# A change to a kernel

A Trainium2 kernel in raw Bass. Each change is traced through the code before it is run; then its result is given, and at the end why.

## The inputs

From the reference program:

~~~python
D_MODEL = 2048
BATCH = 1
SEQ = 512
DEPTH = 1
CHUNK = 64
D_MIX = D_MODEL
SB_HEADS = 8
SB_HEAD_DIM = 128
D_SB = SB_HEADS * SB_HEAD_DIM
POOL_WINDOWS = (2, 4, 8, 16)
POOL_GROUPS = len(POOL_WINDOWS)
D_POOL = D_MIX - D_SB
POOL_GROUP = D_POOL // POOL_GROUPS
D_IN = 4 * D_SB + 2 * D_POOL
Q_BLOCK = 128
EPS = 1e-6
kernel_name = "hybrid_stickbreak_pool_block"
_drawn_inputs = setup_inputs
def setup_inputs(seed: int = 0) -> dict:
    key = jax.random.key(seed)
    ks = jax.random.split(key, 8)
    x = jax.random.normal(ks[0], (BATCH, SEQ, D_MODEL), jnp.float32)
    pre_norm_gain = 1.0 + 0.05 * jax.random.normal(ks[1], (DEPTH, D_MODEL), jnp.float32)
    w_in = jax.random.normal(ks[2], (DEPTH, D_MODEL, D_IN), jnp.float32) * D_MODEL ** -0.5
    w_pool = jax.random.normal(ks[3], (DEPTH, POOL_GROUPS, POOL_GROUP, POOL_GROUP), jnp.float32) * POOL_GROUP ** -0.5
    pool_scale = 1.0 + 0.1 * jax.random.normal(ks[4], (DEPTH, D_POOL), jnp.float32)
    w_out = jax.random.normal(ks[5], (DEPTH, D_MIX, D_MODEL), jnp.float32) * D_MIX ** -0.5
    post_norm_gain = 1.0 + 0.05 * jax.random.normal(ks[6], (DEPTH, D_MODEL), jnp.float32)
    return {"x": x, "pre_norm_gain": pre_norm_gain, "w_in": w_in, "w_pool": w_pool,
            "pool_scale": pool_scale, "w_out": w_out, "post_norm_gain": post_norm_gain}
def setup_inputs(seed=0):
    import zlib
    import numpy as np
    out = dict(_drawn_inputs(seed))
    spreads = {}
    factors = {}
    for name, (base, spread) in spreads.items():
        noise = np.random.default_rng([zlib.crc32(name.encode()), seed]).standard_normal(out[name].shape)
        drawn = base * np.exp(spread * noise) if base else spread * noise
        out[name] = __import__('jax').numpy.asarray(drawn.astype(out[name].dtype))
    for name, factor in factors.items():
        out[name] = (out[name] * factor).astype(out[name].dtype)
    return out
~~~

## The kernel

This version passes the check below. Parts that the changes do not touch are left out, as marked.

~~~python
from contextlib import ExitStack
import concourse.bass as bass
from concourse import mybir
F32 = mybir.dt.float32
F32R = mybir.dt.float32r
ACT = mybir.ActivationFunctionType
ALU = mybir.AluOpType
AX_X = mybir.AxisListType.X
P = 128
BANK = 512
SEQ = 512
D = 2048
KT = D // P
HEADS = 8
HD = 128
D_SB = HEADS * HD
GROUPS = 4
WINDOWS = (2, 4, 8, 16)
MAX_WINDOW = WINDOWS[-1]
TT = SEQ // P
CHUNK = 2048
KC = CHUNK // BANK
KK = KT // KC
PER_HEAD = 5
HEAD_CHUNKS = PER_HEAD * HEADS
OUT_CHUNKS = (D // BANK) * KK
SCALE = float(HD) ** -0.5
EPS = 1e-6
WIDTH = [SEQ - P * b for b in range(TT)]
START = [0, BANK, 2 * BANK, BANK + WIDTH[1]]
TRI_COLS = sum(WIDTH)
PRODUCTS = 7
A11, R1, S2, S4, S3, A12, A22 = range(PRODUCTS)
HALF = SEQ // 2
KH = KT // 2
OPERAND = KH * SEQ
QUARTER = KH * P
UNITS = HEAD_CHUNKS // 2
UNIT_KINDS = PER_HEAD
LAST_UNIT = UNITS - 1
V_STEPS = KT
V_ORDER = [k + half for k in range(KH) for half in (0, KH)]
STEPS = V_STEPS + PRODUCTS * UNITS
RAW_SLOTS = 7
HI_SLOTS = 3
X_SLOTS = 4
ROLE = [[3, 2, 0, 5, 4, 6, 1]]
# ... lines 48 to 50 left out
OUT_KK = (0, 2, 3, 1)
MIX_ORDER = (0, 1, 2, 3, 8, 9, 10, 11, 12, 13, 4, 5, 6, 14, 15, 7)
OUT_HALVES = 2 * KK
OUT_SLOTS = 4
PAIRS = KH // 2
LATE = [("plain", q) for q in range(2 * PAIRS)]
LATE += [(p, q) for q in range(PAIRS) for p in (0, 1, 2, 6)]
LATE += [(3, 0)] + [(4, q) for q in range(PAIRS)] + [(3, q) for q in range(1, PAIRS)]
LATE += [(5, q) for q in range(PAIRS)]
LATE_STEPS = len(LATE)
LATE_SLOTS = 10
LATE_OF = {kind: t for t, kind in enumerate(LATE)}
FORM = 2 * PAIRS
ROW_ORDER = (2, 3, 0, 1)
TAIL_ROWS = (0, 1)
QUADRANT = 32
QUADRANTS = P // QUADRANT
def step_of(u, p):
    return V_STEPS + PRODUCTS * u + p
def half_slot(j):
    return ROLE[LAST_UNIT][j % RAW_SLOTS]
def late_slot(t):
    r = t % LATE_SLOTS
    return half_slot(r + 1) if r < RAW_SLOTS else r
def slot_turns():
    landed = [0] * LATE_SLOTS
    turn = {}
    def lands(key, slot):
        landed[slot] += 1
        turn[key] = 16 * landed[slot]
    for i in range(1, V_STEPS):
        lands(("v", i), i % RAW_SLOTS)
    for u in range(UNITS):
        for p in (1, 0, 4, 3, 5):
            lands((u, p), ROLE[u][p])
    for j in range(OUT_HALVES):
        lands(("half", j), half_slot(j))
    for t in range(LATE_STEPS + 2 * TT):
        lands(("late", t), late_slot(t))
    return turn
TURN = slot_turns()
def hybrid_layer(nc, xT, x, pre_gain, w_v, w_heads, w_pool, pool_scale, w_out, post_gain, out):
    with ExitStack() as ctx:
        def sb(name, shape, dt=F32, scope=ctx):
            return scope.enter_context(nc.sbuf_tensor(name, shape, dt))
        def sem(name):
            return ctx.enter_context(nc.semaphore(name))
# ... lines 98 to 101 left out
            x_rows = sb("x_rows", [P, TT * D], scope=early)
        a_ops = sb("a_ops", [P, PRODUCTS * OPERAND], F32R)
        mix = sb("mix", [P, KT * SEQ])
        with ExitStack() as heads:
            raw = sb("raw", [P, RAW_SLOTS * QUARTER], scope=heads)
        with ExitStack() as heads:
            raw_lo = sb("raw_lo", [P, RAW_SLOTS * QUARTER], F32R, heads)
# ... lines 109 to 126 left out
        out_rstd = sb("out_rstd", [P, TT])
# ... lines 128 to 176 left out
        ps = ctx.enter_context(nc.psum_tensor("ps", [P, 8 * BANK], F32))
        def bank(i):
            return ps[:, i * BANK:(i + 1) * BANK]
        scores = ps[:, 0:TRI_COLS]
        Y = 3
        ACC = 4
        POOL = 6
        V_BANK = ((ACC, ACC + 1, 2, 0), (1, Y, POOL, POOL + 1))
        def product_bank(g):
            return bank(ACC + g % 2)
        def rows_bank(dc, s):
            return bank((ACC if dc % 2 == 0 else 0) + s)
        FORM_BANK = {0: ACC, 5: ACC, 1: ACC + 2, 3: ACC + 2, 2: 0, 4: 0, 6: 2}
        def form_bank(p, i):
            return bank(FORM_BANK[p] + i)
# ... lines 192 to 196 left out
        raw_loaded = [sem(f"raw_loaded{i}") for i in range(LATE_SLOTS)]
# ... lines 198 to 278 left out
        late_hi_done = sem("late_hi_done")
        late_split = sem("late_split")
        late_done = sem("late_done")
        late_summed = sem("late_summed")
        late_t1 = [sem(f"late_t1_{q}") for q in range(PAIRS)]
        late_t3 = [sem(f"late_t3_{q}") for q in range(PAIRS)]
        kept = sem("kept")
        joined = sem("joined")
        c11_done = sem("c11_done")
        POOL_CONSTS = 4
        def turned_part(q):
            return sum1[q * QUADRANT:(q + 1) * QUADRANT, 0:P].rearrange("p (s t) -> p s t", s=TT)
        def rstd_part(to, q):
            return rstd_rows[to * QUADRANT:(to + 1) * QUADRANT, :].rearrange(
                "p (s q t) -> p s q t", s=TT, q=QUADRANTS)[:, :, q, :]
        FINAL_PIECES = 2
        def final_pieces(s):
            n = 2 * FINAL_PIECES if s == TAIL_ROWS[-1] else FINAL_PIECES
            return [(i * D // n, (i + 1) * D // n) for i in range(n)]
        def rows_part(s, a, b):
            at = (KH + 2 * s) * SEQ + a if a < D // 2 else 2 * s * SEQ + a - D // 2
            return mix[:, at:at + b - a]
        def rows_tile_of(s, dc):
            return rows_part(s, dc * BANK, (dc + 1) * BANK)
        def ss_at(s, dc):
            return 4 * s + (0, 1, 3, 2)[dc]
        FORM_TILES = ((2, 2), (2, 3), (3, 2), (3, 3), (0, 3), (1, 3), (0, 2), (1, 2))
        def rows_count(s, dc):
            return TT * dc + s + 1 if dc < 2 else 2 * TT + FORM_TILES.index((s, dc)) + 1
        def late_raw(t, lo=False):
            slot = late_slot(t)
            if slot < RAW_SLOTS:
                return raw_slot(raw_lo if lo else raw, slot)
            if slot < RAW_SLOTS + 2:
                return raw_slot(raw_more_lo if lo else raw_more, slot - RAW_SLOTS)
            return (raw_last_lo if lo else raw_last)[:, :]
        def out_weights_of(dc, q):
            a = q % 2 * QUARTER
            return w_out[KK * dc + q // 2][:, a:a + QUARTER]
        def late_base(t):
            kind, q = LATE[t]
            if kind == "plain":
                return out_weights_of(1, q)
            return out_weights_of(2 if kind in (0, 1, 5, 6) else 3, q if kind in (0, 1, 4) else PAIRS + q)
        OP_AT = {1: 4, 2: 5, 3: 6}
        def s_operand(lo, op, q):
            a = OP_AT[op] * OPERAND + 2 * q * SEQ
            return a_ops[:, a:a + 2 * SEQ].rearrange(
                "p (k t) -> p k t", k=2)[:, :, lo * HALF:(lo + 1) * HALF]
        def s3_operand(lo, q):
            a = 4 * q * SEQ
            return a_ops[:, a:a + 4 * SEQ].rearrange(
                "p (k t) -> p k t", k=2)[:, :, lo * SEQ + HALF:(lo + 1) * SEQ]
        def mix_pair(q, half, tok):
            k = half * KH + 2 * q
            return mix[:, k * SEQ:(k + 2) * SEQ].rearrange(
                "p (k t) -> p k t", k=2)[:, :, tok * HALF:(tok + 1) * HALF]
        def sum_pair(t):
            return t[:, :].rearrange("p (k t) -> p k t", k=2)
        def mix_tile(k):
            return mix[:, k * SEQ:(k + 1) * SEQ]
        def raw_slot(t, slot):
            return t[:, slot * QUARTER:(slot + 1) * QUARTER]
        def hi_slot(g):
            return w_hi[:, g % HI_SLOTS * QUARTER:(g % HI_SLOTS + 1) * QUARTER]
        def step_slot(g):
            if g < V_STEPS:
                return g % RAW_SLOTS
            return ROLE[(g - V_STEPS) // PRODUCTS][(g - V_STEPS) % PRODUCTS]
        def out_weights(lo, slot):
            if slot == OUT_SLOTS - 1:
                return (o_lo3 if lo else o_hi3)[:, :]
            a = (4 + slot) * OPERAND + lo * CHUNK
            return a_ops[:, a:a + CHUNK]
        def mix_part(k, lo):
            a = (2 * k + lo) * SEQ
            return a_ops[:, a:a + SEQ]
# ... lines 356 to 373 left out
        def p0_copy(u):
            return work[:, :] if u % UNIT_KINDS == 0 else unit_tiles(u)[0]
        def p2_copy(u):
            return cumsum[:, MAX_WINDOW:] if u % UNIT_KINDS == 0 else unit_tiles(u)[1]
        block = ctx.enter_context(nc.Block())
        @block.sync
        def _(sp):
            def load_x(i):
                k = V_ORDER[i]
                sp.dma_start(mix_tile(k), xT[:, k * SEQ:(k + 1) * SEQ]).then_inc(x_loaded[i], 16)
            def load_x_rows(s):
                sp.dma_start(x_rows[:, s * D:(s + 1) * D], x[s]).then_inc(x_rows_loaded[s], 16)
            def v_weights(i):
                k = V_ORDER[i]
                a = k % KC * BANK
                return w_v[k // KC:2 * KK:KK, :, a:a + BANK].rearrange("g p c -> p g c")
            def load_v(i):
                if i >= RAW_SLOTS:
                    sp.wait_ge(step_done, i - RAW_SLOTS + 1)
                slot = i % RAW_SLOTS
                sp.dma_start(raw_slot(raw, slot).rearrange("p (g c) -> p g c", g=2),
                             v_weights(i)).then_inc(raw_loaded[slot], 16)
# ... lines 396 to 413 left out
            def load_b(u, p):
                n1, n2 = unit_chunks(u)
                n = n1 if p in (0, 1, 5) else n2
                a = QUARTER if p in (3, 5) else 0
                slot = ROLE[u][p]
                sp.dma_start(raw_slot(raw, slot),
                             w_heads[n][:, a:a + QUARTER]).then_inc(raw_loaded[slot], 16)
            def load_wp(z):
                sp.dma_start(wp_raw[:, :], w_pool[z]).then_inc(wp_loaded, 16)
            for p, last in ((1, 9), (0, 10), (4, 11), (3, 12), (5, 13)):
                sp.wait_ge(step_done, last + 1)
                load_b(0, p)
            for u in range(LAST_UNIT):
                i, r = u // UNIT_KINDS, u % UNIT_KINDS
                if r == 3:
                    sp.wait_ge(y_done, 2 * i + 1)
                    load_wp(2 * i)
                for p, freed in ((1, 0), (0, 1), (4, 2), (3, 3), (5, 4)):
                    sp.wait_ge(step_done, step_of(u, freed) + 1)
                    if r == 3 and p == 3:
                        sp.wait_ge(pool_done, 2 * i + 1)
                        load_wp(2 * i + 1)
                    load_b(u + 1, p)
            def load_half(j):
                slot = half_slot(j)
                a = j % 2 * QUARTER
                sp.dma_start(raw_slot(raw, slot),
                             w_out[OUT_KK[j // 2]][:, a:a + QUARTER]).then_inc(raw_loaded[slot], 16)
            def load_late(t):
                if t < LATE_STEPS:
                    src = late_base(t)
                else:
                    n = t - LATE_STEPS
                    a = n % 2 * QUARTER
                    src = x[ROW_ORDER[n // 2]][:, a:a + QUARTER]
                sp.dma_start(late_raw(t), src).then_inc(raw_loaded[late_slot(t)], 16)
            for j in range(RAW_SLOTS):
                sp.wait_ge(step_done, step_of(LAST_UNIT, j) + 1)
                load_half(j)
            sp.wait_ge(o_split, 1)
            load_half(RAW_SLOTS)
            for t in range(RAW_SLOTS - 1):
                sp.wait_ge(o_split, t + 2)
                load_late(t)
            sp.wait_ge(o_split, OUT_HALVES)
            load_late(RAW_SLOTS - 1)
            sp.wait_ge(o_chunk_done, KK)
            sp.dma_start(post_gain_rows[:, :],
                         post_gain.partition_broadcast(P)).then_inc(rows_gain_loaded, 16)
            load_late(RAW_SLOTS)
            load_late(RAW_SLOTS + 1)
            sp.wait_ge(s_split, 3 * PAIRS)
            load_late(RAW_SLOTS + 2)
            for t in range(LATE_SLOTS, LATE_STEPS + 2 * TT):
                sp.wait_ge(late_done, t - LATE_SLOTS + 1)
                load_late(t)
            stored = 0
            for s in ROW_ORDER:
                for a, b in final_pieces(s):
                    stored += 1
                    sp.wait_ge(final_done, stored)
                    sp.dma_start(out[s][:, a:b], rows_part(s, a, b)).then_inc(out_stored, 16)
            sp.wait_ge(out_stored, 16 * stored)
        @block.scalar
        def _(act):
            act.dma_start(pre_gain_col[:, :], pre_gain).then_inc(gain_loaded, 16)
            act.preload_act_table_set("natural_log_exp_and_others")
            def x_hi_of(i):
                k = V_ORDER[i]
                act.wait_ge(x_loaded[i], 16)
                if i >= X_SLOTS:
                    act.wait_ge(step_done, i - X_SLOTS + 1)
                act.activation(x_hi[i % X_SLOTS][:, :], mix_tile(k), ACT.Copy,
                               scale=pre_gain_col[:, k:k + 1]).then_inc(x_hi_done, 1)
            def w_hi_of(g):
                u, p = (g - V_STEPS) // PRODUCTS, (g - V_STEPS) % PRODUCTS
                slot = step_slot(g)
                if g < V_STEPS:
                    act.wait_ge(raw_loaded[slot], TURN["v", g])
                elif p in (0, 3, 5):
                    act.wait_ge(raw_loaded[slot], TURN[u, p])
                elif p == 1:
                    act.wait_ge(t1_summed, 16 * (u + 1))
# ... lines 497 to 500 left out
                if g >= HI_SLOTS:
                    act.wait_ge(step_done, g - HI_SLOTS + 1)
                act.activation(hi_slot(g), raw_slot(raw, slot), ACT.Copy).then_inc(w_hi_done, 1)
            def square_of(s):
                rows = x_rows[:, s * D:(s + 1) * D]
                act.wait_ge(x_rows_loaded[s], 16)
                act.activation(rows, rows, ACT.Square, accum_out=ss_col[:, s:s + 1]).then_inc(squared, 1)
            def pairs(t, q, half, tok):
                k = half * KH + 2 * q
                return t[:, k * SEQ:(k + 2) * SEQ].rearrange(
                    "p (k t) -> p k t", k=2)[:, :, tok * HALF:(tok + 1) * HALF]
            def operand(lo, op, q):
                a = op * OPERAND + 2 * q * SEQ
                return a_ops[:, a:a + 2 * SEQ].rearrange(
                    "p (k t) -> p k t", k=2)[:, :, lo * HALF:(lo + 1) * HALF]
            def split3(t):
                return t.rearrange("p (k t) -> p k t", k=2)
# ... lines 518 to 599 left out
            def k_hi_of(h, u):
                act.wait_ge(folded, 3 * u + 2)
                act.activation(k_hi[:, :], k_raw[:, :], ACT.Copy).then_inc(qk_hi_done, 1)
            def q_hi_of(h, u):
                act.wait_ge(combined, 4 * u + 4)
                act.activation(q_hi[:, :], q_raw[:, :], ACT.Copy, scale=SCALE).then_inc(qk_hi_done, 1)
            def softplus_exp(h):
                act.wait_ge(scores_done, h + 1)
                act.activation(tri[:, :], scores, ACT.Abs).then_inc(z_abs, 1)
                act.wait_ge(z_abs, h + 1)
                act.activation(tri[:, :], tri[:, :], ACT.Exp, scale=-1.0).then_inc(z_exp, 1)
            def softplus_ln(h):
                act.wait_ge(z_exp, h + 1)
                act.activation(tri[:, :], tri[:, :], ACT.Ln, bias=1.0).then_inc(z_ln, 1)
            def softplus_hi_of(h):
                act.wait_ge(softplus_masked, 2 * h + 2)
                if h % 2 == 1:
                    act.wait_ge(pool_done, h + 1)
                act.activation(tri_hi[:, :], tri[:, :], ACT.Copy).then_inc(softplus_hi, 1)
            def weights_exp_of(h):
                act.wait_ge(logits_done, h + 1)
                act.activation(tri[:, :], scores, ACT.Exp).then_inc(weights_exp, 1)
            def weights_hi_of(h):
                act.wait_ge(weights_masked, 2 * h + 2)
                act.activation(tri_hi[:, :], tri[:, :], ACT.Copy).then_inc(weights_hi, 1)
            def v_hi_of(h):
                if h == 0:
                    act.wait_ge(v_drained, 2 * TT)
                else:
                    act.wait_ge(y_done, h)
                act.activation(v_hi[:, :], mix_tile(h), ACT.Copy).then_inc(v_hi_done, 1)
# ... lines 631 to 645 left out
            def gate_sigmoid(h, which):
                n = 2 * h + which
                act.wait_ge(gate_logsig, n + 1)
                act.activation(gate_work[:, :], gate_work[:, :], ACT.Exp).then_inc(gate_sig, 1)
            def mixed_hi_of(z):
                act.wait_ge(u_mixed, z + 1)
                act.activation(mixed_hi[:, :], work[:, :], ACT.Copy).then_inc(mixed_hi_done, 1)
            def wp_hi_of(z):
                act.wait_ge(wp_loaded, 16 * (z + 1))
                act.activation(wp_hi[:, :], wp_raw[:, :], ACT.Copy).then_inc(wp_hi_done, 1)
            def mix_hi_of(k):
                act.wait_ge(step_done, step_of(LAST_UNIT, k // 4) + 1)
                if k < HEADS:
                    act.wait_ge(y_free, k + 1)
                else:
                    act.wait_ge(pool_free, k - HEADS + 1)
                act.activation(mix_part(k, 0), mix_tile(k), ACT.Copy).then_inc(mix_hi_done, 1)
# ... lines 663 to 774 left out
            def s_hi_of(q, op):
                act.wait_ge(o_chunk_done, op)
                if op == 3:
                    act.wait_ge(s_summed, 3 * PAIRS + 2 * q + 2)
                    src = sum_pair(o_sum[q % 2])
                else:
                    act.wait_ge(s_summed, 3 * q + op)
                    src = sum_pair(o_sum[op - 1])
                act.activation(s_operand(0, op, q), src, ACT.Copy).then_inc(s_hi_done, 1)
            def s3_hi_of(q):
                act.wait_ge(late_done, PAIRS)
                act.wait_ge(s_summed, 3 * q + 3)
                act.activation(s3_operand(0, q), mix_pair(q, 0, 1), ACT.Copy).then_inc(s3_hi_done, 1)
            def late_hi_of(t):
                kind, q = LATE[t]
                if kind == 1:
                    act.wait_ge(late_t1[q], 16)
                elif kind == 4:
                    act.wait_ge(late_t3[q], 16)
                elif kind in (2, 6):
                    act.wait_ge(late_summed, 2 * q + (2, 6).index(kind) + 1)
                else:
                    act.wait_ge(raw_loaded[late_slot(t)], TURN["late", t])
                if t < HI_SLOTS:
                    act.wait_ge(step_done, STEPS)
                    if t == HI_SLOTS - 1:
                        act.wait_ge(s_split, 3 * PAIRS)
                else:
                    act.wait_ge(late_done, t - HI_SLOTS + 1)
                act.activation(hi_slot(t), late_raw(t), ACT.Copy).then_inc(late_hi_done, 1)
            def rows_square(s, dc):
                n = rows_count(s, dc)
                if dc == 0:
                    act.wait_ge(*((rows_done, s + 1) if s < TT - 1 else (o_chunk_done, KK)))
                    src = rows_bank(dc, s)
                elif dc == 1:
                    act.wait_ge(*((rows_done, TT + s) if s < TT - 1 else (late_done, FORM)))
                    src = rows_bank(dc, s)
                elif (s, dc) in ((0, 2), (1, 2)):
                    act.wait_ge(c11_done, s + 1)
                    src = form_bank(5, s)
                else:
                    act.wait_ge(joined, 6 + FORM_TILES.index((s, dc)) + 1)
                    src = rows_tile_of(s, dc)
                if n > 1:
                    act.wait_ge(rows_squared, n - 1)
                at = ss_at(s, dc)
                junk = work[:, :]
                if (s, dc) == (0, 3):
                    act.activation(junk, src, ACT.Square, scale=not_first[:, 0:1],
                                   accum_out=out_ss[:, at:at + 1]).then_inc(rows_squared, 1)
                else:
                    act.activation(junk, src, ACT.Square,
                                   accum_out=out_ss[:, at:at + 1]).then_inc(rows_squared, 1)
            def keep_of(p, i):
                act.wait_ge(late_done, LATE_OF[p, PAIRS - 1] + 1)
                act.wait_ge(s3_split, PAIRS)
                if p == 0:
                    act.activation(rows_tile_of(i, 3), form_bank(0, i), ACT.Copy).then_inc(kept, 1)
                else:
                    act.activation(rows_tile_of(2 + i, 3), form_bank(1, i), ACT.Copy,
                                   scale=-1.0).then_inc(kept, 1)
            for q in range(PAIRS):
                s_hi_of(q, 1)
                s_hi_of(q, 2)
            for q in range(PAIRS):
                s_hi_of(q, 3)
                if q < 2:
                    late_hi_of(q)
            for t in range(LATE_STEPS - 2):
                late_hi_of(t + 2)
                if t == 0:
                    for s in range(TT):
                        rows_square(s, 0)
                if PAIRS <= t < 2 * PAIRS:
                    s3_hi_of(t - PAIRS)
                if t == FORM:
                    for s in range(TT):
                        rows_square(s, 1)
                if t == LATE_OF[0, PAIRS - 1] + 1:
                    keep_of(0, 0)
# ... lines 856 to 865 left out
        def _(dve):
# ... lines 867 to 871 left out
            VEC = 4
            def x_lo_of(i):
                k = V_ORDER[i]
                dve.wait_ge(x_hi_done, i + 1)
                dve.scalar_tensor_tensor(x_lo[i % X_SLOTS][:, :], mix_tile(k), pre_gain_col[:, k:k + 1],
                                         x_hi[i % X_SLOTS][:, :].bitcast(F32),
                                         ALU.mult, ALU.subtract).then_inc(x_split, 1)
            def w_lo_of(g):
                dve.wait_ge(w_hi_done, g + 1)
                slot = step_slot(g)
                dve.tensor_tensor(raw_slot(raw_lo, slot), raw_slot(raw, slot), hi_slot(g).bitcast(F32),
                                  ALU.subtract).then_inc(w_split, 1)
            def w_sum(u, p):
                if p == 2:
                    dve.wait_ge(step_done, step_of(u - 1, 5) + 1 if u else 15)
                    dve.wait_ge(raw_loaded[ROLE[u][3]], TURN[u, 3])
                    dve.wait_ge(t1_summed, 16 * (u + 1))
                    a, b = 1, 3
                else:
                    dve.wait_ge(step_done, step_of(u - 1, 6) + 1 if u else 16)
                    dve.wait_ge(raw_loaded[ROLE[u][5]], TURN[u, 5])
                    dve.wait_ge(w_summed, 2 * u + 1)
                    a, b = 2, 5
                dve.tensor_tensor(raw_slot(raw, ROLE[u][p]), raw_slot(raw, ROLE[u][a]),
                                  raw_slot(raw, ROLE[u][b]), ALU.add).then_inc(w_summed, 1)
            def pairs(t, q, half, tok):
                k = half * KH + 2 * q
                return t[:, k * SEQ:(k + 2) * SEQ].rearrange(
                    "p (k t) -> p k t", k=2)[:, :, tok * HALF:(tok + 1) * HALF]
            def operand(lo, op, q):
                a = op * OPERAND + 2 * q * SEQ
                return a_ops[:, a:a + 2 * SEQ].rearrange(
                    "p (k t) -> p k t", k=2)[:, :, lo * HALF:(lo + 1) * HALF]
            def split3(t):
                return t.rearrange("p (k t) -> p k t", k=2)
# ... lines 907 to 917 left out
            def a_sums(q):
                dve.wait_ge(a_summed, 4 * q + 1)
                dve.scalar_tensor_tensor(split3(sum2[:, :]), split3(sum1[:, :]), -1.0,
                                         pairs(mix, q, 0, 0), ALU.mult,
                                         ALU.subtract).then_inc(a_summed, 1)
                a21 = pairs(mix, q, 0, 1)
                dve.tensor_tensor(a21, pairs(mix, q, 0, 0), a21, ALU.subtract).then_inc(a_summed, 1)
            def a_sum4(q):
                dve.wait_ge(a_split, PRODUCTS * q + R1 + 1)
                dve.wait_ge(a_summed, 4 * q + 2)
                dve.scalar_tensor_tensor(split3(sum1[:, :]), pairs(mix, q, 1, 0), -1.0,
                                         split3(sum2[:, :]), ALU.mult,
                                         ALU.subtract).then_inc(a_summed, 1)
# ... lines 931 to 1029 left out
            def k_lo_of(h):
                dve.wait_ge(qk_hi_done, 2 * h + 1)
                dve.tensor_tensor(k_lo[:, :], k_raw[:, :], k_hi[:, :].bitcast(F32),
                                  ALU.subtract).then_inc(qk_ready, 1)
            def q_lo_of(h):
                dve.wait_ge(qk_hi_done, 2 * h + 2)
                dve.scalar_tensor_tensor(q_lo[:, :], q_raw[:, :], SCALE, q_hi[:, :].bitcast(F32),
                                         ALU.mult, ALU.subtract).then_inc(qk_ready, 1)
            def softplus_of(h):
                dve.wait_ge(z_ln, h + 1)
                dve.scalar_tensor_tensor(tri[:, :], scores, 0.0, tri[:, :],
                                         ALU.max, ALU.add).then_inc(softplus_done, 1)
            def softplus_lo_of(h):
                dve.wait_ge(softplus_hi, h + 1)
                dve.tensor_tensor(tri_lo[:, :], tri[:, :], tri_hi[:, :].bitcast(F32),
                                  ALU.subtract).then_inc(softplus_ready, 1)
            def weights_lo_of(h):
                dve.wait_ge(weights_hi, h + 1)
                dve.tensor_tensor(tri_lo[:, :], tri[:, :], tri_hi[:, :].bitcast(F32),
                                  ALU.subtract).then_inc(weights_ready, 1)
            def v_lo_of(h):
                dve.wait_ge(v_hi_done, h + 1)
                dve.tensor_tensor(v_lo[:, :], mix_tile(h), v_hi[:, :].bitcast(F32),
                                  ALU.subtract).then_inc(v_ready, 1)
            def y_of(h):
                dve.wait_ge(y_done, h + 1)
                dve.wait_ge(gate_done, 2 * h + 2)
                dve.tensor_tensor(mix_tile(h), bank(Y), mix_tile(h), ALU.mult).then_inc(y_free, 1)
            def gate_logsig_of(h, which):
                dve.wait_ge(gate_ln, 2 * h + which + 1)
                src = mix_tile(h if which else HEADS + h)
                dve.scalar_tensor_tensor(gate_work[:, :], src, 0.0, gate_work[:, :],
                                         ALU.min, ALU.subtract).then_inc(gate_logsig, 1)
            def gate_of(h, which):
                dve.wait_ge(gate_sig, 2 * h + which + 1)
                tile = mix_tile(h if which else HEADS + h)
                dve.tensor_tensor(tile, tile, gate_work[:, :], ALU.mult).then_inc(gate_done, 1)
# ... lines 1067 to 1090 left out
            def mixed_lo_of(z):
                dve.wait_ge(mixed_hi_done, z + 1)
                dve.tensor_tensor(mixed_lo[:, :], work[:, :], mixed_hi[:, :].bitcast(F32),
                                  ALU.subtract).then_inc(mixed_ready, 1)
            def wp_lo_of(z):
                dve.wait_ge(wp_hi_done, z + 1)
                dve.tensor_tensor(wp_lo[:, :], wp_raw[:, :], wp_hi[:, :].bitcast(F32),
                                  ALU.subtract).then_inc(wp_ready, 1)
            def pool_of(i, t):
                rows = mix_tile(HEADS + 2 * i + t)
                if i == 0 and t == 0:
                    dve.wait_ge(scale_loaded, 16)
                dve.wait_ge(pool_done, 2 * i + 2)
                dve.wait_ge(gate_done, 2 * (2 * i + 1) + 1)
                dve.scalar_tensor_tensor(rows, bank(POOL + t), pool_scale_col[:, 2 * i + t:2 * i + t + 1],
                                         rows, ALU.mult, ALU.mult).then_inc(pool_free, 1)
            def mix_lo_of(k):
                dve.wait_ge(mix_hi_done, MIX_ORDER.index(k) + 1)
                dve.tensor_tensor(mix_part(k, 1), mix_tile(k), mix_part(k, 0).bitcast(F32),
                                  ALU.subtract).then_inc(mix_split, 1)
# ... lines 1111 to 1243 left out
            def s4_sums(q):
                t = sum_pair(o_sum[q % 2])
                dve.wait_ge(s_split, 2 * PAIRS + max(q - 1, 0))
                dve.tensor_tensor(t, mix_pair(q, 1, 1), mix_pair(q, 1, 0), ALU.subtract).then_inc(s_summed, 1)
                dve.wait_ge(s_summed, 3 * PAIRS + 2 * q + 1)
                dve.tensor_tensor(t, t, mix_pair(q, 0, 1), ALU.add).then_inc(s_summed, 1)
            def s_lo_of(q, op):
                dve.wait_ge(s_hi_done, 2 * PAIRS + q + 1 if op == 3 else 2 * q + op)
                src = o_sum[q % 2] if op == 3 else o_sum[op - 1]
                dve.tensor_tensor(s_operand(1, op, q), sum_pair(src), s_operand(0, op, q).bitcast(F32),
                                  ALU.subtract).then_inc(s_split, 1)
            def s3_lo_of(q):
                dve.wait_ge(s3_hi_done, q + 1)
                dve.tensor_tensor(s3_operand(1, q), mix_pair(q, 0, 1), s3_operand(0, q).bitcast(F32),
                                  ALU.subtract).then_inc(s3_split, 1)
            def late_lo_of(t):
                dve.wait_ge(late_hi_done, t + 1)
                dve.tensor_tensor(late_raw(t, True), late_raw(t), hi_slot(t).bitcast(F32),
                                  ALU.subtract).then_inc(late_split, 1)
            def late_sum(p, q):
                t = LATE_OF[p, q]
                dve.wait_ge(raw_loaded[late_slot(t)], TURN["late", t])
                if p == 2:
                    dve.wait_ge(late_t1[q], 16)
                else:
                    dve.wait_ge(late_summed, 2 * q + 1)
                dve.tensor_tensor(late_raw(t), late_raw(t), late_raw(t - 1), ALU.add).then_inc(late_summed, 1)
            def rows_gain(s, dc):
                gain = post_gain_rows[:, dc * BANK:(dc + 1) * BANK]
                dst = rows_tile_of(s, dc)
                dve.wait_ge(rows_squared, rows_count(s, dc))
                if dc < 2:
                    src = rows_bank(dc, s)
                elif (s, dc) in ((0, 2), (1, 2)):
                    src = form_bank(5, s)
                else:
                    src = dst
                if (s, dc) == (0, 3):
                    dve.scalar_tensor_tensor(dst, src, not_first[:, 0:1], gain, ALU.mult,
                                             ALU.mult).then_inc(rows_free, 1)
                else:
                    dve.tensor_tensor(dst, src, gain, ALU.mult).then_inc(rows_free, 1)
            def join_e2(i):
                dve.wait_ge(late_done, LATE_OF[2, PAIRS - 1] + 1)
                dve.wait_ge(kept, i + 1)
                e = rows_tile_of(i, 3)
                dve.tensor_tensor(e, form_bank(2, i), e, ALU.add).then_inc(joined, 1)
            def join_f(i):
                dve.wait_ge(late_done, LATE_OF[6, PAIRS - 1] + 1)
                dve.wait_ge(joined, i + 1)
                dve.tensor_tensor(rows_tile_of(2 + i, 2), form_bank(6, i), rows_tile_of(i, 3),
                                  ALU.add).then_inc(joined, 1)
            def join_g(i):
                dve.wait_ge(kept, 2 + i + 1)
                g = rows_tile_of(2 + i, 3)
                dve.tensor_tensor(g, g, rows_tile_of(i, 3), ALU.subtract).then_inc(joined, 1)
            def join_second(i):
                dve.wait_ge(late_done, LATE_OF[4, PAIRS - 1] + 1)
                dve.wait_ge(joined, 6)
                f, g = rows_tile_of(2 + i, 2), rows_tile_of(2 + i, 3)
                dve.tensor_tensor(f, form_bank(4, i), f, ALU.add).then_inc(joined, 1)
                dve.tensor_tensor(g, g, form_bank(4, i), ALU.subtract).then_inc(joined, 1)
            def join_c12(i):
                dve.wait_ge(late_done, LATE_OF[3, PAIRS - 1] + 1)
                e = rows_tile_of(i, 3)
                dve.scalar_tensor_tensor(e, e, -1.0, form_bank(3, i), ALU.mult,
                                         ALU.subtract).then_inc(joined, 1)
            def row_mean(s):
                dve.wait_ge(rows_squared, rows_count(s, 3))
                dve.tensor_reduce(out_ms[:, s:s + 1], out_ss[:, 4 * s:4 * s + 4], AX_X,
                                  ALU.add).then_inc(out_summed, 1)
                dve.wait_ge(out_summed, s - 1)
                dve.tensor_scalar(out_ms[:, s:s + 1], out_ms[:, s:s + 1], 1.0 / D, EPS, ALU.mult,
                                  ALU.add).then_inc(out_ms_ready, 1)
            for q in range(PAIRS):
                s_sums(q)
                s_lo_of(q, 1)
                s_lo_of(q, 2)
            for q in range(PAIRS):
                s4_sums(q)
                s_lo_of(q, 3)
                if q < 2:
                    late_lo_of(q)
            dve.wait_ge(rows_gain_loaded, 16)
            for t in range(LATE_STEPS - 2):
                if LATE[t + 2][0] == 1:
                    late_sum(2, LATE[t + 2][1])
                if LATE[t + 2][0] == 2:
                    late_sum(6, LATE[t + 2][1])
                late_lo_of(t + 2)
                if t == 0:
                    dve.wait_ge(s_summed, 5 * PAIRS)
                    for s in range(TT):
                        rows_gain(s, 0)
# ... lines 1338 to 1344 left out
                    join_e2(1)
                if t == LATE_OF[6, PAIRS - 1] + 1:
                    join_f(0)
                    join_f(1)
                    join_g(0)
                    join_g(1)
                if t == LATE_OF[4, PAIRS - 1] + 1:
                    join_second(0)
                    join_second(1)
                if t == LATE_OF[4, PAIRS - 1] + 2:
                    for n in range(4):
                        rows_gain(*FORM_TILES[n])
                if t == LATE_OF[4, PAIRS - 1] + 3:
                    row_mean(2)
                    row_mean(3)
                if t == LATE_OF[3, PAIRS - 1] + 1:
                    join_c12(0)
                    join_c12(1)
            def row_final(s):
                n = ROW_ORDER.index(s)
                for dc in range(TT):
                    dve.wait_ge(rows_free, rows_count(s, dc))
                dve.wait_ge(out_rstd_ready, n + 1)
                for a, b in final_pieces(s):
                    t = LATE_STEPS + 2 * n + a // QUARTER
                    dve.wait_ge(raw_loaded[late_slot(t)], TURN["late", t])
                    rows = rows_part(s, a, b)
                    dve.scalar_tensor_tensor(rows, rows, out_rstd[:, s:s + 1],
                                             late_raw(t)[:, a % QUARTER:a % QUARTER + b - a],
                                             ALU.mult, ALU.add).then_inc(final_done, 1)
            row_final(2)
            for i in range(2):
                rows_gain(i, 3)
            row_final(3)
            for n, s in enumerate(TAIL_ROWS):
                dve.tensor_reduce(out_ms[:, s:s + 1], out_ss[:, 4 * s:4 * s + 3], AX_X,
                                  ALU.add).then_inc(out_summed, 1)
                dve.wait_ge(out_summed, 2 + 2 * n + 1)
# ... lines 1383 to 1392 left out
        def _(pool):
            pool.iota(positions[:, :], [[1, MAX_WINDOW]], base=1, channel_multiplier=0,
                      allow_small_or_imprecise_dtypes=True).then_inc(pool_const, 1)
            pool.memset(fill[:, :], -1.0).then_inc(pool_const, 1)
            pool.wait_ge(pool_const, 2)
# ... lines 1398 to 1404 left out
            def mask(done):
                for first, step in ((START[0], START[1] - START[0]), (START[3], START[2] - START[3])):
                    sq = tri[:, first:first + 2 * step].rearrange("p (b c) -> p b c", b=2)[:, :, 0:P]
                    pool.affine_select(out=sq, in_=sq, compare_op=ALU.is_gt, fill=0.0, base=0,
                                       pattern=[[0, 2], [1, P]], channel_multiplier=-1).then_inc(done, 1)
            def add_b(u, p, done):
                slot = ROLE[u][p]
                a = 0 if p == 1 else QUARTER
                pool.wait_ge(raw_loaded[slot], TURN[u, p])
                if u:
                    pool.wait_ge(w_hi_done, step_of(u - 1, p) + 1)
                pool.dma_start(raw_slot(raw, slot), w_heads[unit_chunks(u)[1]][:, a:a + QUARTER],
                               accum_op=ALU.add).then_inc(done, 16)
# ... lines 1418 to 1435 left out
            def add_late(p, q):
                t = LATE_OF[p, q]
                pool.wait_ge(raw_loaded[late_slot(t)], TURN["late", t])
                pool.dma_start(late_raw(t), out_weights_of(3, q if p == 1 else PAIRS + q),
                               accum_op=ALU.add).then_inc((late_t1 if p == 1 else late_t3)[q], 16)
# ... lines 1441 to 1444 left out
            def row_rstd(n, s):
                pool.wait_ge(out_ms_ready, n + 1)
                pool.tensor_tensor(out_rstd[:, s:s + 1], out_ms[:, s:s + 1], neg_half[:, 0:1],
                                   ALU.pow).then_inc(out_rstd_ready, 1)
# ... lines 1449 to 1451 left out
        def _(pe):
            def three(dst, sta, mov, first, last):
                pe.matmul(dst, sta[0], mov[0], start=first, stop=False, skip_group_check=True)
                pe.matmul(dst, sta[0], mov[1], start=False, stop=False, skip_group_check=True)
                return pe.matmul(dst, sta[1], mov[0], start=False, stop=last, skip_group_check=True)
            def both(pair, a, b):
                return pair[0][:, a:b], pair[1][:, a:b]
# ... lines 1459 to 1515 left out
            def tri_part(b, skip=0):
                return START[b] + skip * P, START[b] + WIDTH[b]
# ... lines 1518 to 1592 left out
            def mix_needed(c):
                pe.wait_ge(mix_split, (4, 8, 15, 16)[c])
# ... lines 1595 to 1611 left out
            for c in range(2, KK):
                pe.wait_ge(o_split, 2 * (c + 1))
                mix_needed(c)
                for s in range(TT):
                    mm = rows_tile(0, s, c)
                    if c == KK - 1 and s < TT - 1:
                        mm.then_inc(rows_done, 1)
                mm.then_inc(o_chunk_done, 1)
            def late_weights(t, k):
                cols = slice(k * BANK, (k + 1) * BANK)
                return hi_slot(t)[:, cols], late_raw(t, True)[:, cols]
            def plain_step(t):
                q = LATE[t][1]
                pe.wait_ge(late_split, t + 1)
                for s in range(TT):
                    if t == 0 and s == Y:
                        pe.wait_ge(y_free, HEADS)
                    for k in range(2):
                        tile = 2 * q + k
                        mm = three(rows_bank(1, s),
                                   both((mix_part(tile, 0), mix_part(tile, 1)), s * P, (s + 1) * P),
                                   late_weights(t, k), t == 0 and k == 0, t == FORM - 1 and k == 1)
                    if t == FORM - 1 and s < TT - 1:
                        mm.then_inc(rows_done, 1)
                mm.then_inc(late_done, 1)
            def form_operand(p, tile, i):
                if p in OP_AT:
                    a = OP_AT[p] * OPERAND + tile * SEQ + i * P
                    return a_ops[:, a:a + P], a_ops[:, a + HALF:a + HALF + P]
                k = tile + (KH if p in (5, 6) else 0)
                a = i * P + (HALF if p in (4, 6) else 0)
                return both((mix_part(k, 0), mix_part(k, 1)), a, a + P)
            def form_tile(t, i):
                p, q = LATE[t]
                for k in range(2):
                    mm = three(form_bank(p, i), form_operand(p, 2 * q + k, i), late_weights(t, k),
                               p in (0, 1, 2, 4, 6) and q == 0 and k == 0,
                               p in (3, 4, 5, 6) and q == PAIRS - 1 and k == 1)
                return mm
            def form_step(t):
                p, q = LATE[t]
                pe.wait_ge(late_split, t + 1)
                if q == 0:
                    if p in (0, 1):
                        pe.wait_ge(rows_free, TT)
                    if p in (1, 2):
                        pe.wait_ge(s_split, 2 * PAIRS)
                    if p == 2:
                        pe.wait_ge(rows_free, TT + 2)
                    if p == 6:
                        pe.wait_ge(rows_free, 2 * TT)
                    if p == 3:
                        pe.wait_ge(s_split, 3 * PAIRS)
                        pe.wait_ge(kept, 4)
                    if p == 4:
                        pe.wait_ge(s3_split, PAIRS)
                        pe.wait_ge(joined, 2)
                    if p == 5:
                        pe.wait_ge(kept, 2)
                form_tile(t, 0)
                form_tile(t, 1).then_inc(late_done, 1)
            for t in range(FORM):
                plain_step(t)
            for t in range(FORM, LATE_STEPS - 2):
                form_step(t)
            t = LATE_STEPS - 2
            pe.wait_ge(late_split, t + 1)
            form_tile(t, 0)
            pe.wait_ge(late_split, t + 2)
            form_tile(t + 1, 0).then_inc(c11_done, 1)
            form_tile(t, 1)
            form_tile(t + 1, 1).then_inc(c11_done, 1)
def kernel(x, pre_norm_gain, w_in, w_pool, pool_scale, w_out, post_norm_gain):
    import numpy as np
    import concourse.bacc as bacc
    from concourse.bass_utils import run_bass_kernel_spmd
    x, w_in, w_out = np.asarray(x)[0], np.asarray(w_in)[0], np.asarray(w_out)[0]
    w_pool = np.asarray(w_pool)[0]
    def features_first(a):
        return a.reshape(-1, P, a.shape[-1]).transpose(1, 0, 2)
    def moving(w):
        c = w.reshape(KT // KC, KC, P, -1, BANK).transpose(3, 0, 2, 1, 4)
        return c.reshape(-1, P, CHUNK)
    parts = w_in.reshape(KT, P, 6, HEADS, P).transpose(3, 2, 1, 0, 4)
    heads = parts[:, [0, 1, 3, 4, 5]].reshape(HEAD_CHUNKS, P, CHUNK)
    arrays = {
        "xT": features_first(x.T).reshape(P, KT * SEQ),
        "x": x.reshape(TT, P, D),
        "pre_gain": np.asarray(pre_norm_gain).reshape(KT, P).T,
        "w_v": moving(w_in[:, 2 * D_SB:3 * D_SB]),
        "w_heads": heads,
        "w_pool": w_pool.reshape(2 * GROUPS, P, 2 * P),
        "pool_scale": np.asarray(pool_scale).reshape(2 * GROUPS, P).T,
        "w_out": moving(w_out),
        "post_gain": np.asarray(post_norm_gain).reshape(D),
    }
    arrays = {name: np.ascontiguousarray(a) for name, a in arrays.items()}
    nc = bacc.Bacc("TRN2", target_bir_lowering=False, num_devices=1)
    args = {name: nc.dram_tensor(name, a.shape, F32, kind="ExternalInput").ap()
            for name, a in arrays.items()}
    out = nc.dram_tensor("out", (TT, P, D), F32, kind="ExternalOutput").ap()
    hybrid_layer(nc, out=out, **args)
    result = run_bass_kernel_spmd(nc, [arrays], core_ids=[0])
    return result.results[0]["out"].reshape(1, SEQ, D)
~~~

## The check

Each version is built for the chip and then run in the instruction-level simulator with its race detector on. The run must end, and the outputs must be finite and agree with the reference within bounds. A version can fail by a data race, a semaphore race, a deadlock, NaN or inf, wrong values, a read of memory that it has not written, or a refusal by the build. The simulator fills memory that was never written with NaN and refuses most reads of bytes that still belong to an earlier tile.

## Change 1, to the kernel above

~~~diff
--- before.py
+++ after.py
@@ -60,6 +60,9 @@
 LATE_STEPS = len(LATE)
 LATE_SLOTS = 10
 LATE_OF = {kind: t for t, kind in enumerate(LATE)}
+LAST = LATE_OF[5, 0]
+SPLIT_ORDER = list(range(LAST - PAIRS)) + [t for q in range(PAIRS) for t in (LAST - PAIRS + q, LAST + q)]
+SPLIT_AT = {t: n for n, t in enumerate(SPLIT_ORDER)}
 FORM = 2 * PAIRS
 ROW_ORDER = (2, 3, 0, 1)
 TAIL_ROWS = (0, 1)
@@ -341,6 +344,11 @@
             return t[:, slot * QUARTER:(slot + 1) * QUARTER]
         def hi_slot(g):
             return w_hi[:, g % HI_SLOTS * QUARTER:(g % HI_SLOTS + 1) * QUARTER]
+        def late_hi(t):
+            if t < LAST:
+                return hi_slot(t)
+            a = OP_AT[1] * OPERAND + (t - LAST) * QUARTER
+            return a_ops[:, a:a + QUARTER]
         def step_slot(g):
             if g < V_STEPS:
                 return g % RAW_SLOTS
@@ -465,7 +473,10 @@
             sp.wait_ge(s_split, 3 * PAIRS)
             load_late(RAW_SLOTS + 2)
             for t in range(LATE_SLOTS, LATE_STEPS + 2 * TT):
-                sp.wait_ge(late_done, t - LATE_SLOTS + 1)
+                if t - LATE_SLOTS < LAST:
+                    sp.wait_ge(late_done, t - LATE_SLOTS + 1)
+                else:
+                    sp.wait_ge(c11_done, 1)
                 load_late(t)
             stored = 0
             for s in ROW_ORDER:
@@ -799,9 +810,11 @@
                     act.wait_ge(step_done, STEPS)
                     if t == HI_SLOTS - 1:
                         act.wait_ge(s_split, 3 * PAIRS)
-                else:
+                elif t < LAST:
                     act.wait_ge(late_done, t - HI_SLOTS + 1)
-                act.activation(hi_slot(t), late_raw(t), ACT.Copy).then_inc(late_hi_done, 1)
+                else:
+                    act.wait_ge(late_done, LATE_OF[1, PAIRS - 1] + 1)
+                act.activation(late_hi(t), late_raw(t), ACT.Copy).then_inc(late_hi_done, 1)
             def rows_square(s, dc):
                 n = rows_count(s, dc)
                 if dc == 0:
@@ -841,8 +854,10 @@
                 s_hi_of(q, 3)
                 if q < 2:
                     late_hi_of(q)
-            for t in range(LATE_STEPS - 2):
+            for t in range(LAST - 2):
                 late_hi_of(t + 2)
+                if t + 2 >= LAST - PAIRS:
+                    late_hi_of(t + 2 + PAIRS)
                 if t == 0:
                     for s in range(TT):
                         rows_square(s, 0)
@@ -1257,8 +1272,8 @@
                 dve.tensor_tensor(s3_operand(1, q), mix_pair(q, 0, 1), s3_operand(0, q).bitcast(F32),
                                   ALU.subtract).then_inc(s3_split, 1)
             def late_lo_of(t):
-                dve.wait_ge(late_hi_done, t + 1)
-                dve.tensor_tensor(late_raw(t, True), late_raw(t), hi_slot(t).bitcast(F32),
+                dve.wait_ge(late_hi_done, SPLIT_AT[t] + 1)
+                dve.tensor_tensor(late_raw(t, True), late_raw(t), late_hi(t).bitcast(F32),
                                   ALU.subtract).then_inc(late_split, 1)
             def late_sum(p, q):
                 t = LATE_OF[p, q]
@@ -1325,7 +1340,7 @@
                 if q < 2:
                     late_lo_of(q)
             dve.wait_ge(rows_gain_loaded, 16)
-            for t in range(LATE_STEPS - 2):
+            for t in range(LAST - 2):
                 if LATE[t + 2][0] == 1:
                     late_sum(2, LATE[t + 2][1])
                 if LATE[t + 2][0] == 2:
@@ -1351,15 +1366,14 @@
                 if t == LATE_OF[4, PAIRS - 1] + 1:
                     join_second(0)
                     join_second(1)
-                if t == LATE_OF[4, PAIRS - 1] + 2:
-                    for n in range(4):
-                        rows_gain(*FORM_TILES[n])
-                if t == LATE_OF[4, PAIRS - 1] + 3:
-                    row_mean(2)
-                    row_mean(3)
-                if t == LATE_OF[3, PAIRS - 1] + 1:
-                    join_c12(0)
-                    join_c12(1)
+                if t + 2 >= LAST - PAIRS:
+                    late_lo_of(t + 2 + PAIRS)
+            for n in range(4):
+                rows_gain(*FORM_TILES[n])
+            row_mean(2)
+            row_mean(3)
+            join_c12(0)
+            join_c12(1)
             def row_final(s):
                 n = ROW_ORDER.index(s)
                 for dc in range(TT):
@@ -1619,7 +1633,7 @@
                 mm.then_inc(o_chunk_done, 1)
             def late_weights(t, k):
                 cols = slice(k * BANK, (k + 1) * BANK)
-                return hi_slot(t)[:, cols], late_raw(t, True)[:, cols]
+                return late_hi(t)[:, cols], late_raw(t, True)[:, cols]
             def plain_step(t):
                 q = LATE[t][1]
                 pe.wait_ge(late_split, t + 1)
@@ -1650,7 +1664,7 @@
                 return mm
             def form_step(t):
                 p, q = LATE[t]
-                pe.wait_ge(late_split, t + 1)
+                pe.wait_ge(late_split, SPLIT_AT[t] + 1)
                 if q == 0:
                     if p in (0, 1):
                         pe.wait_ge(rows_free, TT)
@@ -1666,21 +1680,19 @@
                     if p == 4:
                         pe.wait_ge(s3_split, PAIRS)
                         pe.wait_ge(joined, 2)
-                    if p == 5:
-                        pe.wait_ge(kept, 2)
                 form_tile(t, 0)
                 form_tile(t, 1).then_inc(late_done, 1)
             for t in range(FORM):
                 plain_step(t)
-            for t in range(FORM, LATE_STEPS - 2):
+            for t in range(FORM, LAST):
                 form_step(t)
-            t = LATE_STEPS - 2
-            pe.wait_ge(late_split, t + 1)
-            form_tile(t, 0)
-            pe.wait_ge(late_split, t + 2)
-            form_tile(t + 1, 0).then_inc(c11_done, 1)
-            form_tile(t, 1)
-            form_tile(t + 1, 1).then_inc(c11_done, 1)
+            pe.wait_ge(kept, 2)
+            for i in range(2):
+                for t in range(LAST, LATE_STEPS):
+                    if i == 0:
+                        pe.wait_ge(late_split, SPLIT_AT[t] + 1)
+                    mm = form_tile(t, i)
+                mm.then_inc(c11_done, 1)
 def kernel(x, pre_norm_gain, w_in, w_pool, pool_scale, w_out, post_norm_gain):
     import numpy as np
     import concourse.bacc as bacc
~~~

### Trace

1. The diff, hunk by hunk.
- Constants: `LAST`, `SPLIT_ORDER`, `SPLIT_AT`.
- `late_hi(t)`: steps from `LAST` put their high part in `a_ops`, from `OP_AT[1] * OPERAND`.
- SP: the reload wait in the `load_late` loop becomes `c11_done` >= 1 when `t - LATE_SLOTS >= LAST`.
- ACT `late_hi_of`: a new wait and a new destination for t >= `LAST`.
- ACT loop: shorter, with late p = 5 splits interleaved.
- DVE `late_lo_of`: count from `SPLIT_AT`, operand `late_hi`.
- DVE loop: shorter, interleaved; `rows_gain`, `row_mean` and `join_c12` move after it.
- PE `late_weights` and `form_step`: `late_hi`, `SPLIT_AT`; the p = 5 `kept` wait moves.
- PE tail: all four p = 5 steps run for i = 0, then for i = 1. `late_done` is no longer raised by them; `c11_done` is raised once per i.

2. Numbers. PAIRS = 4. Plain steps are t = 0..7 and p = 0, 1, 2, 6 fill 8..23. (3,0) is 24, (4,0..3) are 25..28, (3,1..3) are 29..31, (5,0..3) are 32..35. `LATE_STEPS` = 36 and `LAST` = 32. `SPLIT_ORDER` is 0..27, then 28, 32, 29, 33, 30, 34, 31, 35.

3. Do ACT and DVE issue in that order? Both issue 0 and 1 first. Loop t = 0 gives 2, and t = 25 gives 27. t = 26 gives 28 then 32, and t = 29 gives 31 then 35. `SPLIT_AT[32]` = 29 so DVE waits for 30, and `SPLIT_AT[31]` = 34 so it waits for 35. On DVE, `late_lo_of(t + 2 + PAIRS)` sits at the end of the same trip, so `late_split` counts in the same order. The counts match.

4. Where do the new high parts lie? `OPERAND` = 8 * 512 = 4096 and `QUARTER` = 1024, so the four pieces fill `a_ops` columns 16384..20479, exactly operand 4. `mix_part(15, 1)` ends at 32 * 512 = 16384, just below. `s3_operand(1, 3)` ends at 8192. The p = 2 and 3 operands begin at 20480. Operand 4 is read by p = 1 only, whose last step is `LATE_OF[1, 3]` = 21. ACT waits `late_done` >= 22, and PE raises it once per step up to 31, so those reads are finished. The region is F32R like the other matmul operands, and DVE reads it through `bitcast(F32)`. Legal and ordered.

5. Can the interleaving deadlock? `late_hi_of(32)` needs load 32, which needs `late_done` >= 23. `late_hi_of(35)` needs load 35, at `late_done` >= 26. ACT reaches these after `late_hi_of(28)` (>= 26) and `late_hi_of(31)` (>= 29). PE step 28 needs `late_split` >= 29, which precedes the split of 32; step 29 needs 31, which includes it. The printed waits form no cycle.

6. Are any thresholds now unreachable? `late_done` tops out at 32. `join_c12` waits `LATE_OF[3, 3] + 1` = 32, and SP's t = 41 waits 41 - 10 + 1 = 32. Both are reached. Only t = 42 and 43 take `c11_done`.

7. Which bytes do loads 42 and 43 write? `late_slot(42)`: r = 2, `half_slot(3)` = `ROLE[LAST_UNIT][3]`, in `raw`. Step 32 also has r = 2, so the same slot. Load 43 and step 33 share r = 3. The DMA writes `late_raw(t)`, in `raw`. What PE reads for step 32 is `late_raw(t, True)`, in `raw_lo`. Are those different bytes?

8. The allocation reads:
`with ExitStack() as heads:` / `raw = sb("raw", [P, RAW_SLOTS * QUARTER], scope=heads)`
`with ExitStack() as heads:` / `raw_lo = sb("raw_lo", [P, RAW_SLOTS * QUARTER], F32R, heads)`
The first scope closes and releases `raw` just before `raw_lo`, of the same size, is allocated. `raw_lo` is thus the same storage under another dtype. Space agrees: `a_ops` 114688 + `mix` 32768 + two separate 28672 + `w_hi` at least 12288 = 217088 bytes per partition, above the about 208 KiB (212992) that the Trainium skill, on SBUF, gives as usable on trn2, before any other tensor. The code order agrees too: `late_sum(2, q)` reads `late_raw(t - 1)` in the trip before `late_lo_of` of that kind-1 step, as an in-place split demands. So `late_lo_of` overwrites the raw weights with their low parts, and the slot stays live until PE's last read of it.

9. When is that last read? The new PE tail is
`for i in range(2):` / `for t in range(LAST, LATE_STEPS):` / `mm = form_tile(t, i)` / `mm.then_inc(c11_done, 1)`.
For i = 0 it runs tiles 32, 33, 34, 35, and `c11_done` becomes 1 when (35, 0) completes. For i = 1 it begins with `form_tile(32, 1)`, which calls `late_weights(32, k)` and reads `late_raw(32, True)` for k = 0 and 1 as the moving operand `mov[1]`. Then `form_tile(33, 1)` reads the slot of 33.

10. What holds load 42? Only `sp.wait_ge(c11_done, 1)`, after load 41's `late_done` >= 32. Once the first increment lands, SP may issue the DMA of `x[1][:, 0:QUARTER]` into the slot of step 32 while PE still has `form_tile(32, 1)` to run. Load 43 follows with no further wait and meets `form_tile(33, 1)` likewise. Could something later on SP or PE order them? The PE tail has only `late_split` waits, and those only for i = 0. The DMA waits on no second increment. Before the change, load 42 waited `late_done` >= 33, raised after both tiles of step 32, and load 43 waited 34. That order is lost.

11. The high part escapes this, because `late_hi(32)` lies in `a_ops`, which those loads do not touch. Loads 36..41 reuse the slots of steps 26..31 and wait for those steps' `late_done`, so they stay sound.

12. The other tail accesses. `pe.wait_ge(kept, 2)` precedes every p = 5 matmul, covering `keep_of(0, 0)` and `keep_of(0, 1)` on banks 4 and 5. `rows_square(0, 2)` waits `c11_done` >= 1 and reads bank 4 while PE writes bank 5 for i = 1; `rows_square(1, 2)` waits for 2. No bank is shared.

13. The moved DVE tail. `joined` reaches 2 (`join_e2`), 6 (`join_f`, `join_g`), 10 (`join_second`) and 12 (`join_c12`). `rows_gain` of the first four form tiles needs squares that wait on `joined` 7..10, all raised inside the loop by trip 29. Order kept. ACT lines 856 to 865 and DVE lines 1338 to 1344 are left out.

14. Weighing. Split order, operand 4, thresholds and banks hold. The fault is the DMA write of loads 42 and 43 against PE's reads of the low weights of steps 32 and 33 for i = 1. Nothing orders them whatever the timing, so the race detector should report it; wrong values would be only a possible consequence. No fault with an earlier place was found. The forecast is a data race.

Verdict before the run: it fails with a data race (chance of passing: 6 in 100).

### Result

The version failed with a data race.

~~~text
RaceCondition: Single-core race (core 0)
WRITE(raw) without proper synchronization with prior op READ(raw_lo) which is PE instruction #3722, but this WRITE is only synchronized with PE instructions through #3720. The current op is SDMA packets on HWDGE queue of SP (qSPDynamicHW) engines 0,1,2,3,4,5,6,7,8,9,10,11,12,13,14,15 (#197 on engine 0).
Prior Instruction I-7893 :  PE Matmult out=[dt.float32@ps_set+2560:[[4096, 128], [1, 512]]] in=[dt.float32r@raw_lo_set+5120:[[7168, 128], [1, 512]], dt.float32r@a_ops_set+8320:[[28672, 128], [1, 128]]] start_tensor_calc=False stop_tensor_calc=False tile_size=(128, 128) tile_position=(0, 0) 
Current Instruction I-416 :  SP DMACopy wait:S[c11_done]>=1 out=[dt.float32@raw_set+5120:[[7168, 128], [1, 1024]]] in=[dt.float32@x_set+262144:[[2048, 128], [1, 1024]]] queue=qSPDynamicHW mode=Copy oob_is_err=True cce_op=AluOpType.bypass single_packet=False ant_dge_precooked=True  update:S[raw_loaded5]+=16
~~~

## Trying a fix

Step 10 found it. `x_set+262144` is `x[1]`, so the write at `raw_set+5120` is load 42. #3722 reads `raw_lo_set+5120` in `form_tile(32, 1)`, beyond #3720, the last that `c11_done` >= 1 covers. Load 43 needs the second increment too.

~~~diff
--- before.py
+++ after.py
@@ -477,5 +477,5 @@
                     sp.wait_ge(late_done, t - LATE_SLOTS + 1)
                 else:
-                    sp.wait_ge(c11_done, 1)
+                    sp.wait_ge(c11_done, 2)
                 load_late(t)
             stored = 0
~~~

The second increment comes from the last matmul of `form_tile(35, 1)`, after every read of the slots of steps 32 and 33, so loads 42 and 43 are both ordered. PE's tail waits only on `kept` and `late_split`, neither of which needs those loads, so the wait is reachable. No count or storage changes. The remaining risk is a fault hidden by this one, likely only in the left-out ACT or DVE lines, and it weighs little. Chance of passing: 93 in 100.

The patched version passed the check.

The run confirms that the second `c11_done` increment orders loads 42 and 43 and can be reached; the patched version was not run on a chip. The patch cures the fault and keeps the tile-major tail. It orders slightly more than the rule asks: load 42 could start once `form_tile(32, 1)` has completed, and load 43 after `form_tile(33, 1)`, but both now wait for `form_tile(35, 1)`.

## Why change 1 failed

The rule, from the message and the code, is that a reload must wait for the last reader of its bytes, under either name of the shared storage. Before the change, `late_done` was raised after both tiles of step 32 and again after both tiles of step 33, and loads 42 and 43 waited for those counts (33 and 34); steps 34 and 35 did not raise it.

A chip could be harmed too (not run). The Trainium skill calls engines unsynchronized except by semaphores, so `x` may replace low weights still to be read.

The trace in hindsight. Cause and pair were reached. Step 10 decided it, resting on steps 7 to 9. The message settles step 8's inferred aliasing, and the passing run bears out that the missing order was the only fault that the check finds.

Step 8 has one false aside, "in the trip before `late_lo_of`": `late_sum(2, ...)` and that `late_lo_of` stand in the same trip, the sum first. Its conclusion survives. Step 10 says that the PE tail has only `late_split` waits; `pe.wait_ge(kept, 2)` stands there too, as step 12 says, but before the i = 0 tiles, so it orders nothing against loads 42 and 43. Step 4's "read by p = 1 only" holds only among the late steps: `out_weights(lo, 0)` names the same columns of `a_ops` for the earlier output chunks. PE issues the matmuls of that stage before late step 0, and matmuls complete in program order, so `late_done` >= 22 covers them too and the step's conclusion stands. The `w_hi` size in step 8 came from its indexing, since its allocation is left out. Load 43 against step 33 (steps 7 and 10) is not named by the message; it follows from the same wait, and the patched version orders it with the same edit.

To carry over. When a matmul loop is turned from step-major to tile-major, recheck every reload that waits on its semaphore: an increment after the first tile's pass over the steps no longer means that any step's weights, under either name of the shared buffer, have been read for the last time.
